# Transformer block with attention, spatial gating and product-key expert layer

A Trainium2 kernel in Tile, and a series of changes to it. Each change is traced through the code, then its result is given.

The kernel runs five token tiles of 128 rows, in the groups `G1` (two tiles) and `G2` (three), through attention, a gated branch and an expert layer. `gemm` streams weights over the sync queue, splits them into `hi` and `lo` parts and accumulates three matmuls per `k` and tile in PSUM, while the generators in `side` and `bg` are advanced between steps. `G1` gathers its expert rows. For `G2`, 384 accumulating DMAs on the Pool queue scatter the gates into a zeroed DRAM matrix `wd[ti]`, which `dense_peer` multiplies with dense activations and feeds to the `V` matmuls. Tile derives most waits; `declare_no_dep` frees the 16 scatters of one head from each other, and `rounds` with `behind` adds manual edges from one head to the next.

## The inputs

The reference program's inputs, by name, type and shape:

~~~text
x_prompt: float32 [1, 512, 2048]
x_sample: float32 [8, 16, 2048]
cache_k_swa: float32 [1, 8, 128, 2, 64]
cache_v_swa: float32 [1, 8, 128, 2, 64]
norm_mix_g: float32 [1, 2048]
w_in: float32 [1, 2048, 7424]
sgu_norm_g: float32 [1, 1024]
sgu_w_s: float32 [1, 8, 128, 128]
sgu_b_s: float32 [1, 8, 128]
attn_sinks: float32 [1, 16]
rel_bias_table: float32 [32, 16]
w_branch_attn: float32 [1, 1024, 2048]
w_branch_sgu: float32 [1, 1024, 2048]
w_out: float32 [1, 2048, 2048]
norm_ffn_g: float32 [1, 2048]
peer_w_query: float32 [1, 2048, 2048]
peer_sub_keys: float32 [1, 8, 2, 128, 128]
peer_expert_u: float32 [1, 16384, 2048]
peer_expert_v: float32 [1, 16384, 2048]
norm_final_g: float32 [2048]
~~~

## The kernel

This version passes the check below.

~~~python
import math
from contextlib import ExitStack
import concourse.bass as bass
import concourse.tile as tile
from concourse import mybir
F32 = mybir.dt.float32
F32R = mybir.dt.float32r
I32 = mybir.dt.int32
U32 = mybir.dt.uint32
AF = mybir.ActivationFunctionType
ALU = mybir.AluOpType
AX = mybir.AxisListType
PSUM = bass.MemoryType.PSUM
DRAM = bass.MemoryType.DRAM
D = 2048
KC = 16
EPS = 1e-6
NB = 14
BLK_Q, BLK_VS, BLK_U, BLK_GA, BLK_GB = 0, 2, 4, 6, 10
NEG = -1e30
SAMPLE = 4
LEAD = 16
RATE_A = 1.35
RATE_Q = 0.6
RATE_W = 1.28
RATE_C = 1.5
RATE_D = 1.5
SQ = 0.6
SW = 1.6
SA = 0.8
S1 = 0.7
N_SLOT = 10
N_EV = 3
N_LOAD = 4
N_STAGE = 6
N_W = 5
D_W = 6
D_RAW = 4
D_STAGE = 5
D_LOAD = 4
N_RAW = 4
N_ACC = 6
LOWG = -600
PLG = 2
EL = 4
SC = 2.2
SP = 1.5
SP1 = 1.5
EARLY = 8
RATE_T = 1.5
RATE_B = 1.35
RATE_G = 1.0
PLQ = 2
def body(tc, A, O):
    nc = tc.nc
    with ExitStack() as ctx:
        const = ctx.enter_context(tc.tile_pool(name="const", bufs=1))
        dr = ctx.enter_context(tc.tile_pool(name="dr", bufs=1, space=DRAM))
        mt = ctx.enter_context(tc.tile_pool(name="mt", bufs=12))
        gp = ctx.enter_context(tc.tile_pool(name="gp", bufs=1))
        pa = ctx.enter_context(tc.tile_pool(name="pa", bufs=N_ACC, space=PSUM))
        pm = ctx.enter_context(tc.tile_pool(name="pm", bufs=8 - N_ACC, space=PSUM))
        cfg = dict(s=N_SLOT, e=N_EV, b=N_LOAD, S=N_STAGE, raw=N_RAW, w=N_W)
        work = ExitStack()
        pools = {}
        def open_work(name):
            pools["wk"] = work.enter_context(tc.tile_pool(name="wk" + name, bufs=1, reuse_waits="tile"))
            pools["st"] = work.enter_context(tc.tile_pool(name="st" + name, bufs=1, reuse_waits="tile"))
        open_work("a")
        uid = [0]
        def nm(s):
            uid[0] += 1
            return f"{s}_{uid[0]}"
        def mtile(shape, dt=F32):
            return mt.tile(shape, dt, name=nm("m"), tag="m")
        def slot(shape=(128, 512), dt=F32):
            return pools["wk"].tile(list(shape), dt, name=nm("s"), tag="s", bufs=cfg["s"])
        def stage(shape=(128, 512), dt=F32):
            return pools["wk"].tile(list(shape), dt, name=nm("S"), tag="S", bufs=cfg["S"])
        def evs(shape=(128, 512)):
            return pools["wk"].tile(list(shape), F32, name=nm("e"), tag="e", bufs=cfg["e"])
        def load(src, shape=(128, 512), before=None):
            t = pools["wk"].tile(list(shape), F32, name=nm("b"), tag="b", bufs=cfg["b"])
            d = nc.sync.dma_start(t, src)
            if before:
                behind(d.ins, before)
            return t
        def acc():
            return pa.tile([128, 512], F32, name=nm("acc"), tag="acc")
        def misc(shape=(128, 512)):
            return pm.tile(list(shape), F32, name=nm("pm"), tag="pm")
        ident = const.tile([128, 128], F32, name="ident")
        nc.sync.dma_start(ident, A["ident"])
        io128 = const.tile([128, 128], F32, name="io128")
        nc.gpsimd.iota(io128, pattern=[[1, 128]], base=0, channel_multiplier=0,
                       allow_small_or_imprecise_dtypes=True)
        eps = const.tile([128, 1], F32, name="eps")
        nc.vector.memset(eps, EPS)
        io16 = const.tile([128, 16], F32, name="io16")
        nc.gpsimd.iota(io16, pattern=[[1, 16]], base=0, channel_multiplier=0,
                       allow_small_or_imprecise_dtypes=True)
        gmix = const.tile([128, KC], F32, name="gmix")
        nc.sync.dma_start(gmix, A["gmix"])
        zero = const.tile([128, 512], F32, name="zero")
        nc.gpsimd.memset(zero, 0.0)
        toff = const.tile([128, 1], F32, name="toff")
        nc.gpsimd.iota(toff, pattern=[[0, 1]], base=0, channel_multiplier=16384,
                       allow_small_or_imprecise_dtypes=True)
        kT_all = [slot() for _ in range(2)]
        for kv in range(2):
            nc.vector.memset(kT_all[kv], 0.0)
        v_all = slot((128, 4, 128))
        stats = const.tile([128, 208], F32, name="stats")
        nstat = [0]
        def stat(w=1):
            nstat[0] += w
            assert nstat[0] <= 208
            return stats[:, nstat[0] - w:nstat[0]]
        def rstd(ss, n, name):
            r = stat()
            nc.scalar.activation(r, ss, AF.Sqrt, bias=eps, scale=1.0 / n)
            nc.vector.reciprocal(r, r)
            return r
        def split(hi, lo, src, scale=None, E=None):
            if scale is None:
                mark[0] = nc.scalar.copy(hi, src).ins
                (E or nc.vector).tensor_sub(lo, src, hi.bitcast(F32))
            else:
                nc.scalar.activation(hi, src, AF.Copy, scale=scale)
                nc.vector.scalar_tensor_tensor(lo, src, scale, hi.bitcast(F32),
                                               op0=ALU.mult, op1=ALU.subtract)
        bg = []
        nlo = [0]
        deep = [False]
        pl = [0]
        mark = [None]
        def after(ins):
            if mark[0] is not None:
                tc.add_manual_dep(ins, mark[0].name, mybir.DependencyInfo(
                    mybir.DependencyClass.Sync, mybir.DependencyReason.DATA), reason="pace")
        due = [0.0]
        def tick(n):
            due[0] += n
            while due[0] >= 1.0 and bg:
                due[0] -= 1.0
                while bg:
                    try:
                        with tc.high_priority(offset=LOWG):
                            next(bg[0])
                        break
                    except StopIteration:
                        bg.pop(0)
        side = []
        steps = [S1, 0.0]
        def pump(n=None):
            steps[1] += steps[0] if n is None else n
            while steps[1] >= 1.0:
                steps[1] -= 1.0
                while side:
                    try:
                        next(side[0])
                        break
                    except StopIteration:
                        side.pop(0)
        G1, G2 = (0, SAMPLE), (1, 2, 3)
        wd = {ti: dr.tile([128, 16384], F32, name=nm("wd")) for ti in G2}
        pend = []
        owed = [0.0]
        rounds = {ti: [[]] for ti in G2}
        def behind(ins, before):
            for p in before:
                tc.add_manual_dep(ins, p.name, mybir.DependencyInfo(
                    mybir.DependencyClass.Sync, mybir.DependencyReason.DATA), reason="same element")
        def scatter_tick(n=SC):
            owed[0] = owed[0] + n if pend else 0.0
            while owed[0] >= 1.0 and pend:
                owed[0] -= 1.0
                ti, idx, g, h, k = pend.pop(0)
                d = nc.gpsimd.indirect_dma_start(
                    out=wd[ti].rearrange("t (e o) -> (t e) o", o=1),
                    out_offset=bass.IndirectOffsetOnAxis(ap=idx[:, h * 16 + k:h * 16 + k + 1], axis=0),
                    in_=g[:, h * 16 + k:h * 16 + k + 1], in_offset=None, compute_op=ALU.add)
                key = f"wd{ti}_{h}"
                if k:
                    tc.declare_no_dep(d.ins, group=key, reason="the 16 experts of a head are distinct")
                else:
                    rounds[ti].append([])
                tc.add_to_no_dep_group(key, d.ins)
                behind(d.ins, rounds[ti][-2])
                rounds[ti][-1].append(d.ins)
        def drain():
            while side:
                pump(1)
        def gemm(lhs, k0, K, src, evict, ticks=0, width=512):
            n = len(lhs)
            accs = [acc() for _ in range(n)]
            for kc in range(K // 2):
                raw = pools["st"].tile([128, 2, width], F32, name=nm("raw"), tag="raw", bufs=cfg["raw"])
                nc.sync.dma_start(raw, src[:, 2 * kc:2 * kc + 2, :])
                for kk in range(2):
                    k = 2 * kc + kk
                    hi = pools["st"].tile([128, width], F32R, name=nm("whi"), tag="whi", bufs=cfg["w"])
                    lo = pools["st"].tile([128, width], F32R, name=nm("wlo"), tag="wlo", bufs=cfg["w"])
                    nlo[0] += 1
                    m = pl[0]
                    split(hi, lo, raw[:, kk, :], E=nc.gpsimd if m and nlo[0] % m == 0 else None)
                    for i in range(n):
                        xh, xl = lhs[i][0][:, k0 + k, :], lhs[i][1][:, k0 + k, :]
                        o = accs[i][:, 0:width]
                        nc.tensor.matmul(o, xh, hi, start=(k == 0), stop=False)
                        nc.tensor.matmul(o, xh, lo, start=False, stop=False)
                        nc.tensor.matmul(o, xl, hi, start=False, stop=(k == K - 1))
                pump()
                tick(ticks / 2)
                scatter_tick()
            for i in range(n):
                evict(i, accs[i])
        bvd = dr.tile([16, 128, 384], F32, name="bvd")
        def bias_table():
            for _ in range(6):
                yield
            tab = evs((32, 16))
            nc.sync.dma_start(tab, A["table"])
            oh = evs((32, 384))
            nc.sync.dma_start(oh, A["onehot"])
            p = misc()
            nc.tensor.matmul(p[:16, :384], tab, oh, start=True, stop=True)
            bv = evs((16, 384))
            nc.vector.tensor_copy(bv, p[:16, :384])
            for r in range(0, 128, 32):
                nc.sync.dma_start(bvd[:, r:r + 32, :], bv.unsqueeze(1).to_broadcast([16, 32, 384]))
                yield
        def bias_src(g):
            return bass.AP(tensor=bvd.tensor, offset=bvd.offset + g * 128 * 384 + 127,
                           ap=[[383, 128], [8 * 128 * 384, 2], [1, 256]])
        def softmax(S, sink):
            c = const.tile([128, 8], F32, name=nm("c8"), tag="c8", bufs=8)
            mx, nmx, es, sm = c[:, 0:2], c[:, 2:4], c[:, 4:6], c[:, 6:8]
            nc.vector.tensor_reduce(mx, S, axis=AX.X, op=ALU.max)
            nc.vector.tensor_max(mx, mx, sink)
            nc.vector.tensor_scalar_mul(nmx, mx, -1.0)
            nc.vector.tensor_sub(es, sink, mx)
            yield
            nc.scalar.activation(es, es, AF.Exp)
            for kv in range(2):
                nc.scalar.activation(S[:, kv, :], S[:, kv, :], AF.Exp, bias=nmx[:, kv:kv + 1],
                                     accum_out=sm[:, kv:kv + 1])
            yield
            nc.vector.tensor_add(sm, sm, es)
            nc.vector.reciprocal(sm, sm)
            for kv in range(2):
                nc.scalar.activation(S[:, kv, :], S[:, kv, :], AF.Copy, scale=sm[:, kv:kv + 1])
            yield
        def staggered(gens):
            live = []
            gens = list(gens)
            while gens or live:
                for g in list(live):
                    if next(g, 1):
                        live.remove(g)
                if gens:
                    live.append(gens.pop(0))
                    next(live[-1])
                if live:
                    yield
        def att_prompt(ti, qT, sinks, osT):
            nk = 1 if ti == 0 else 2
            c0 = 128 * (2 - nk)
            kn = 128 * nk
            def scores(half, gg, Ss):
                S = stage((128, 2, 256))
                Ss.append(S)
                nc.sync.dma_start(S, bias_src(half * 4 + gg))
                nc.gpsimd.memset(S[0:64, :, 192:256], NEG)
                nc.gpsimd.memset(S[64:128, :, 0:64], NEG)
                ps = misc((128, 2, 256))
                for kv in range(2):
                    nc.tensor.matmul(ps[:, kv, c0:], qT[half][:, gg, :],
                                     kT_all[kv][:, ti * 128 + 128 - kn:ti * 128 + 128],
                                     start=True, stop=True)
                Sv = S[:, :, c0:]
                nc.vector.scalar_tensor_tensor(Sv, ps[:, :, c0:], 0.125, Sv, op0=ALU.mult, op1=ALU.add)
                yield from softmax(Sv, sinks[:, half * 4 + gg, :])
            for half in range(2):
                Ss = []
                yield from staggered(scores(half, gg, Ss) for gg in range(4))
                po = misc()
                for kv in range(2):
                    for kb in range(2 - nk, 2):
                        pt = misc((128, 4, 128))
                        for gg in range(4):
                            nc.tensor.transpose(pt[:, gg, :], Ss[gg][:, kv, kb * 128:kb * 128 + 128], ident)
                        PT = stage()
                        nc.scalar.copy(PT, pt.rearrange("p g t -> p (g t)"))
                        yield
                        nc.tensor.matmul(po[kv * 64:kv * 64 + 64, :],
                                         v_all[:, ti - 1 + kb, kv * 64:kv * 64 + 64], PT,
                                         start=(kb == 2 - nk), stop=(kb == 1))
                pv = po.rearrange("p (g t) -> p g t", g=4)
                split(osT[0][:, half * 4:half * 4 + 4, :], osT[1][:, half * 4:half * 4 + 4, :], pv)
                yield
        def sample_consts(vnat, out):
            vnd = dr.tile([128, 128], F32, name="vnd")
            nc.sync.dma_start(vnd, vnat)
            yield
            kc = mtile([128, 2, 8, 128])
            nc.vector.memset(kc, 0.0)
            for kv in range(2):
                nc.sync.dma_start(kc[kv * 64:kv * 64 + 64, kv], A["kcT"][kv * 64:kv * 64 + 64])
            vc = mtile([128, 8, 128])
            nc.sync.dma_start(vc, A["vc"])
            sk = stat(2)
            nc.sync.dma_start(sk, A["sinks_s"])
            bias = slot((128, 2, 144))
            for kv in range(2):
                nc.sync.dma_start(bias[:, kv, :],
                                  bass.AP(tensor=bvd.tensor, offset=bvd.offset + kv * 8 * 128 * 384 + 127,
                                          ap=[[128 * 384, 8], [383, 16], [1, 144]]))
            vn = mtile([16, 8, 128])
            nc.sync.dma_start(vn, vnd.rearrange("(b t) d -> t b d", b=8))
            out.extend((kc, vc, vn, sk, bias))
            yield
        def att_sample(qT, kTn, C, osT):
            kc, vc, vn, sk, bias = C
            def one(b):
                ps = misc((128, 2, 256))
                qb = stage((128, 8, 16))
                for half in range(2):
                    nc.vector.tensor_copy(qb[:, half * 4:half * 4 + 4, :], qT[half][:, :, b * 16:b * 16 + 16])
                qb2 = qb.rearrange("p g q -> p (g q)")
                for kv in range(2):
                    nc.tensor.matmul(ps[:, kv, 0:128], qb2, kc[:, kv, b, :], start=True, stop=True)
                    nc.tensor.matmul(ps[:, kv, 128:144], qb2, kTn[:, kv, b * 16:b * 16 + 16],
                                     start=True, stop=True)
                S = stage((128, 2, 144))
                nc.vector.scalar_tensor_tensor(S, ps[:, :, 0:144], 0.125, bias, op0=ALU.mult, op1=ALU.add)
                yield from softmax(S, sk)
                pt = misc((128, 4, 128))
                for kv in range(2):
                    nc.tensor.transpose(pt[:, kv, :], S[:, kv, 0:128], ident)
                    nc.tensor.transpose(pt[0:16, 2 + kv, :], S[:, kv, 128:144], ident)
                PT = stage((128, 4, 128))
                nc.scalar.copy(PT[:, 0:2, :], pt[:, 0:2, :])
                nc.scalar.copy(PT[0:16, 2:4, :], pt[0:16, 2:4, :])
                yield
                po = misc()
                for kv in range(2):
                    o = po[kv * 64:kv * 64 + 64, 0:128]
                    nc.tensor.matmul(o, vc[:, b, kv * 64:kv * 64 + 64], PT[:, kv, :], start=True, stop=False)
                    nc.tensor.matmul(o, vn[:, b, kv * 64:kv * 64 + 64], PT[0:16, 2 + kv, :], start=False, stop=True)
                pv = po[:, 0:128].rearrange("p (g q) -> p g q", g=8)
                split(osT[0][:, 0:8, b * 16:b * 16 + 16], osT[1][:, 0:8, b * 16:b * 16 + 16], pv)
            yield from staggered(one(b) for b in range(8))
        def sgu(ti, zd, osT):
            smp = ti == SAMPLE
            vg = []
            ss = stat(3)
            for hf in range(2):
                v = load(zd[hf])
                g = stage()
                nc.scalar.activation(g, v, AF.Gelu_apprx_tanh)
                nc.scalar.activation(v, g, AF.Square, accum_out=ss[:, hf:hf + 1])
                vg.append(g)
            nc.vector.tensor_add(ss[:, 2:3], ss[:, 0:1], ss[:, 1:2])
            r = rstd(ss[:, 2:3], 1024, "rv")
            yield
            bt = stat(8)
            nc.sync.dma_start(bt, A["bs_s" if smp else "bs"])
            for hf in range(2):
                c = slice(hf * 512, hf * 512 + 512)
                v = vg[hf]
                sgb = load(A["sgu_g"][:, c].to_broadcast([128, 512]))
                nc.vector.scalar_tensor_tensor(v, v, r, sgb, op0=ALU.mult, op1=ALU.mult)
                if smp:
                    nc.sync.dma_start(O["new_sgu"][:, c], v)
                if smp:
                    w = stage((128, 4, 128))
                    nc.vector.memset(w, 0.0)
                    for b in range(8):
                        nc.sync.dma_start(w[b * 16:b * 16 + 16, :, b * 16:b * 16 + 16],
                                          A["wsT"][0:16, hf * 4:hf * 4 + 4, 0:16])
                else:
                    w = load(A["wsT"][:, hf * 4:hf * 4 + 4, :], (128, 4, 128))
                nc.gpsimd.affine_select(w, w, pattern=[[0, 4], [1, 128]], base=0,
                                        channel_multiplier=-1, compare_op=ALU.is_ge, fill=0.0)
                u = load(zd[2 + hf])
                nc.scalar.activation(u, u, AF.Gelu_apprx_tanh)
                ps = misc((128, 4, 128))
                for j in range(4):
                    nc.tensor.matmul(ps[:, j, :], w[:, j, :], v[:, j * 128:j * 128 + 128],
                                     start=True, stop=True)
                for j in range(4):
                    cj = slice(j * 128, j * 128 + 128)
                    nc.vector.scalar_tensor_tensor(u[:, cj], ps[:, j, :], bt[:, hf * 4 + j:hf * 4 + j + 1],
                                                   u[:, cj], op0=ALU.add, op1=ALU.mult)
                yield
                pt = misc((128, 4, 128))
                for j in range(4):
                    nc.tensor.transpose(pt[:, j, :], u[:, j * 128:j * 128 + 128], ident)
                split(osT[0][:, hf * 4:hf * 4 + 4, :], osT[1][:, hf * 4:hf * 4 + 4, :], pt)
                yield
        route = {}
        ready = []
        def prep(G, xgT, r1, order):
            for i, c in order:
                if c == 0:
                    xgT.append((mtile([128, KC, 128], F32R), mtile([128, KC, 128], F32R)))
                xh, xl = xgT[i]
                k = slice(4 * c, 4 * c + 4)
                x = stage((128, 4, 128))
                nc.sync.dma_start(x, A["xT"][G[i]][:, k, :])
                (nc.gpsimd if len(G) == 3 else nc.vector).tensor_mul(
                    x, x, gmix[:, k].unsqueeze(2).to_broadcast([128, 4, 128]))
                split(xh[:, k, :], xl[:, k, :], x)
                yield
            for i, ti in enumerate(G):
                s4 = stat(5)
                for c in range(4):
                    xn = load(A["xn"][ti][:, c * 512:c * 512 + 512])
                    nc.scalar.activation(xn, xn, AF.Square, accum_out=s4[:, c:c + 1])
                nc.vector.tensor_reduce(s4[:, 4:5], s4[:, 0:4], axis=AX.X, op=ALU.add)
                r1.append(rstd(s4[:, 4:5], D, "r1"))
                yield
        sinks = const.tile([128, 8, 2], F32, name="sinks")
        nc.sync.dma_start(sinks, A["sinks"])
        def clear(n, c):
            if n == 2:
                w = wd[G2[c // 4]][:, c % 4 * 4096:c % 4 * 4096 + 4096]
                d = nc.sync.dma_start(w.rearrange("t (k e) -> t k e", k=8),
                                      zero.unsqueeze(1).to_broadcast([128, 8, 512]))
                rounds[G2[c // 4]][0].append(d.ins)
        def mix(G, xgT, r1, ticks):
            n = len(G)
            half = lambda: (lambda t: (t[:, 0], t[:, 1]))(mtile([128, 2, 8, 128], F32R))
            zd = [[dr.tile([128, 512], F32, name=nm("zd")) for _ in range(4)] for _ in G]
            gd = [[dr.tile([128, 512], F32, name=nm("gd")) for _ in range(4)] for _ in G]
            kTn, C = None, []
            if SAMPLE in G:
                kTn = slot((128, 2, 128))
                nc.vector.memset(kTn, 0.0)
            def ev_kv(i, a):
                while len(r1) < n:
                    pump(1)
                ti = G[i]
                kn = evs((128, 128))
                nc.scalar.activation(kn, a[:, 0:128], AF.Copy, scale=r1[i])
                vt = slot((128, 128)) if ti == SAMPLE else v_all[:, ti, :]
                nc.scalar.activation(vt, a[:, 128:256], AF.Copy, scale=r1[i])
                if ti == 3:
                    nc.sync.dma_start(O["new_k_p"], kn)
                    nc.sync.dma_start(O["new_v_p"], vt)
                if ti == SAMPLE:
                    nc.sync.dma_start(O["new_k_s"], kn)
                    nc.sync.dma_start(O["new_v_s"], vt)
                    side.append(sample_consts(vt, C))
                pt = misc()
                nc.tensor.transpose(pt[:, 0:128], kn, ident)
                for kv in range(2):
                    h = slice(kv * 64, kv * 64 + 64)
                    nc.scalar.copy(kTn[h, kv, :] if ti == SAMPLE else kT_all[kv][h, ti * 128:ti * 128 + 128],
                                   pt[h, 0:128])
            late_ticks, ticks = ticks, (RATE_B if ticks else 0)
            gemm(xgT, 0, KC, A["w_kv"], ev_kv, ticks, width=256)
            qT = [[slot((128, 4, 128)) for _ in range(2)] for _ in G]
            for nb in range(2):
                def ev_q(i, a):
                    qn = evs()
                    nc.scalar.activation(qn, a, AF.Copy, scale=r1[i])
                    pt = misc((128, 4, 128))
                    for j in range(4):
                        nc.tensor.transpose(pt[:, j, :], qn[:, j * 128:j * 128 + 128], ident)
                    nc.scalar.copy(qT[i][nb], pt)
                gemm(xgT, 0, KC, A["w_in"][BLK_Q + nb], ev_q, ticks)
            at = [half() for _ in G]
            for i, ti in enumerate(G):
                if ti == SAMPLE:
                    side.append(att_sample(qT[i], kTn, C, at[i]))
                else:
                    side.append(att_prompt(ti, qT[i], sinks, at[i]))
            for nb in range(4):
                def ev_z(i, a):
                    z = evs()
                    nc.scalar.activation(z, a, AF.Copy, scale=r1[i])
                    nc.sync.dma_start(zd[i][nb], z)
                gemm(xgT, 0, KC, A["w_in"][BLK_VS + nb], ev_z, ticks)
                clear(n, nb)
            ticks = late_ticks
            h1 = [stat() for _ in G]
            for i in range(n):
                nc.vector.tensor_scalar_mul(h1[i], r1[i], 0.5)
            for nb in range(4):
                def ev_gb(i, a):
                    z = evs()
                    nc.scalar.activation(z, a, AF.Tanh, scale=h1[i])
                    nc.sync.dma_start(gd[i][nb], z)
                gemm(xgT, 0, KC, A["w_in"][BLK_GB + nb], ev_gb, ticks)
                clear(n, 4 + nb)
            hs = [mtile([128, D]) for _ in G]
            for nb in range(4):
                cs = slice(nb * 512, nb * 512 + 512)
                def ev_ga(i, a):
                    nc.scalar.activation(hs[i][:, cs], a, AF.Tanh, scale=h1[i])
                gemm(xgT, 0, KC, A["w_in"][BLK_GA + nb], ev_ga, ticks)
                clear(n, 8 + nb)
            drain()
            sg = [half() for _ in G]
            for i, ti in enumerate(G):
                side.append(sgu(ti, zd[i], sg[i]))
            pace = steps[0]
            steps[0] = SP if n == 3 else SP1
            for nb in range(4):
                cs = slice(nb * 512, nb * 512 + 512)
                def ev_pa(i, a):
                    h = hs[i][:, cs]
                    nc.vector.scalar_tensor_tensor(h, h, 1.0, a, op0=ALU.add, op1=ALU.mult)
                gemm(at, 0, 8, A["w_pa"][nb], ev_pa, ticks)
            drain()
            steps[0] = pace
            if n == 2:
                side.append(first(nextg, EARLY))
            hT = [(mtile([128, KC, 128], F32R), mtile([128, KC, 128], F32R)) for _ in G]
            for nb in range(4):
                cs = slice(nb * 512, nb * 512 + 512)
                def ev_pb(i, a):
                    t = load(gd[i][nb])
                    nc.vector.scalar_tensor_tensor(t, t, 1.0, a, op0=ALU.add, op1=ALU.mult)
                    nc.vector.tensor_add(t, t, hs[i][:, cs])
                    pt = misc((128, 4, 128))
                    for j in range(4):
                        nc.tensor.transpose(pt[:, j, :], t[:, j * 128:j * 128 + 128], ident)
                    s = slice(nb * 4, nb * 4 + 4)
                    split(hT[i][0][:, s, :], hT[i][1][:, s, :], pt, scale=0.5)
                gemm(sg, 0, 8, A["w_pb"][nb], ev_pb, ticks)
            x2T = [(mtile([128, KC, 128], F32R), mtile([128, KC, 128], F32R)) for _ in G]
            x1d = [dr.tile([128, D], F32, name=nm("x1d")) for _ in G]
            xgd = [dr.tile([128, D], F32, name=nm("xgd")) for _ in G]
            s4 = [stat(5) for _ in G]
            for nb in range(4):
                cs = slice(nb * 512, nb * 512 + 512)
                gf = evs()
                nc.sync.dma_start(gf, A["gffn"][:, cs].to_broadcast([128, 512]))
                def ev_o(i, a):
                    t = load(A["xn"][G[i]][:, cs])
                    nc.vector.tensor_add(t, t, a)
                    nc.sync.dma_start(x1d[i][:, cs], t)
                    xg = evs()
                    nc.scalar.activation(xg, t, AF.Square, accum_out=s4[i][:, nb:nb + 1])
                    nc.vector.tensor_mul(xg, t, gf)
                    if n == 2:
                        nc.sync.dma_start(xgd[i][:, cs], xg)
                    pt = misc((128, 4, 128))
                    for j in range(4):
                        nc.tensor.transpose(pt[:, j, :], xg[:, j * 128:j * 128 + 128], ident)
                    s = slice(nb * 4, nb * 4 + 4)
                    split(x2T[i][0][:, s, :], x2T[i][1][:, s, :], pt)
                gemm(hT, 0, KC, A["w_out"][nb], ev_o, ticks)
            r2 = []
            for i in range(n):
                nc.vector.tensor_reduce(s4[i][:, 4:5], s4[i][:, 0:4], axis=AX.X, op=ALU.add)
                r2.append(rstd(s4[i][:, 4:5], D, "r2"))
            return x2T, r2, x1d, xgd
        def query(G, x2T, r2, x1d, xgd, ticks):
            n = len(G)
            R = [top_tiles() for _ in G]
            scs = [mtile([128, 16, 128]) for _ in G]
            if n == 2:
                for i, ti in enumerate(G):
                    route[ti] = ([], const.tile([128, 128], F32, name=nm("g")), r2[i], x1d[i], xgd[i])
                    bg.append(gather_peer(ti))
            else:
                ig = [(slot((128, 128), I32), slot((128, 128))) for _ in G]
            for nb in range(4):
                sub = load(A["subT"][:, nb * 4:nb * 4 + 4, :], (128, 4, 128))
                def ev_r(i, a):
                    q = evs()
                    nc.scalar.activation(q, a, AF.Copy, scale=r2[i])
                    pt = misc((128, 4, 128))
                    for j in range(4):
                        nc.tensor.transpose(pt[:, j, :], q[:, j * 128:j * 128 + 128], ident)
                    qt = evs((128, 4, 128))
                    nc.scalar.copy(qt, pt)
                    ps = misc((128, 4, 128))
                    for j in range(4):
                        nc.tensor.matmul(ps[:, j, :], qt[:, j, :], sub[:, j, :], start=True, stop=True)
                    sc = scs[i][:, nb * 4:nb * 4 + 4, :]
                    nc.scalar.copy(sc, ps)
                    side.append(tops(R[i], 2 * nb, sc))
                    if n == 2:
                        side.append(pair_index(R[i], G[i], nb))
                    else:
                        side.append(entries(R[i], i, ig[i], nb))
                gemm(x2T, 0, KC, A["w_q"][nb], ev_r, ticks)
            def fin():
                for i, ti in enumerate(G):
                    gates(route[ti][1], R[i][2])
                    yield
            if n == 2:
                side.append(fin())
        def top16(v, ix, s, w):
            t = stage((128, w))
            nc.vector.max(v[:, 0:8], s)
            nc.vector.max_index(ix[:, 0:8], v[:, 0:8], s)
            nc.vector.match_replace(t, v[:, 0:8], s, -3e38)
            nc.vector.max(v[:, 8:16], t)
            nc.vector.max_index(ix[:, 8:16], v[:, 8:16], t)
        def top_tiles():
            v, ix = slot((128, 384)), slot((128, 384), U32)
            return tuple(f(t) for f in (
                lambda t: t[:, 0:256].rearrange("p (h c k) -> p h c k", h=8, c=2),
                lambda t: t[:, 256:384].rearrange("p (h k) -> p h k", h=8)) for t in (v, ix))
        def tops(R, h0, sc):
            sv, si, cv, ci = R
            for h in range(2):
                for p in range(2):
                    top16(sv[:, h0 + h, p, :], si[:, h0 + h, p, :], sc[:, h * 2 + p, :], 128)
                yield
            cand = stage((128, 2, 80))
            v0, v1 = sv[:, h0:h0 + 2, 0, :], sv[:, h0:h0 + 2, 1, :]
            nc.vector.tensor_add(cand[:, :, 0:16], v1, v0[:, :, 0:1].to_broadcast([128, 2, 16]))
            nc.vector.tensor_add(cand[:, :, 16:72].rearrange("p h (a b) -> p h a b", a=7),
                                 v0[:, :, 1:8].unsqueeze(3).to_broadcast([128, 2, 7, 8]),
                                 v1[:, :, 0:8].unsqueeze(2).to_broadcast([128, 2, 7, 8]))
            nc.vector.tensor_add(cand[:, :, 72:80], v0[:, :, 8:16], v1[:, :, 0:1].to_broadcast([128, 2, 8]))
            for h in range(2):
                top16(cv[:, h0 + h, :], ci[:, h0 + h, :], cand[:, h, :], 80)
            yield
        def places(c, out):
            n = c.shape[1]
            u = stage((128, 2, n, 16), U32)
            f = stage((128, 2, n, 16))
            a, b = out[:, 0], out[:, 1]
            nc.vector.tensor_scalar(u[:, 1], c, 8.0, 0.0, op0=ALU.subtract, op1=ALU.max)
            nc.vector.tensor_single_scalar(u[:, 0], u[:, 1], 3, op=ALU.logical_shift_right)
            nc.vector.tensor_single_scalar(u[:, 1], u[:, 1], 7, op=ALU.bitwise_and)
            nc.vector.tensor_copy(out, u)
            nc.vector.tensor_copy(f[:, 0], c)
            nc.vector.scalar_tensor_tensor(f[:, 1], f[:, 0], 72.0, b, op0=ALU.is_ge, op1=ALU.mult)
            nc.vector.tensor_add(a, a, f[:, 1])
            nc.vector.tensor_sub(b, b, f[:, 1])
            nc.vector.tensor_scalar_min(f[:, 1], f[:, 0], 8.0)
            nc.vector.scalar_tensor_tensor(f[:, 1], f[:, 0], 16.0, f[:, 1], op0=ALU.is_lt, op1=ALU.mult)
            nc.vector.tensor_add(b, b, f[:, 1])
        def lookup(o, pos, table):
            t = stage((128, 2, 16, 16))
            nc.vector.tensor_tensor(t, pos.unsqueeze(3).to_broadcast([128, 2, 16, 16]),
                                    io16[:, None, None, :].to_broadcast([128, 2, 16, 16]), op=ALU.is_equal)
            nc.vector.tensor_mul(t, t, table.unsqueeze(2).to_broadcast([128, 2, 16, 16]))
            nc.vector.tensor_reduce(o, t, axis=AX.X, op=ALU.add)
        def pair(R, q):
            sv, si, cv, ci = R
            hs = slice(2 * q, 2 * q + 2)
            f = stage((128, 6, 2, 16))
            places(ci[:, hs], f[:, 0:2])
            nc.vector.tensor_copy(f[:, 2:4], si[:, hs].rearrange("p h c k -> p c h k"))
            for p in range(2):
                lookup(f[:, 4 + p], f[:, p], f[:, 2 + p])
            return f
        def pair_index(R, ti, q):
            f = pair(R, q)
            idx = const.tile([128, 32], I32, name=nm("idx"))
            nc.vector.scalar_tensor_tensor(idx.rearrange("p (h k) -> p h k", h=2), f[:, 4], 128.0, f[:, 5],
                                           op0=ALU.mult, op1=ALU.add)
            route[ti][0].append(idx)
            yield
        def entries(R, i, ig, q):
            f = pair(R, q)
            c = slice(32 * q, 32 * q + 32)
            nc.vector.scalar_tensor_tensor(f[:, 5], f[:, 4], 128.0, f[:, 5], op0=ALU.mult, op1=ALU.add)
            nc.vector.tensor_scalar(ig[0][:, c].rearrange("p (h k) -> p h k", h=2), f[:, 5], toff, None, op0=ALU.add)
            yield
            gates(ig[1][:, c], R[2][:, 2 * q:2 * q + 2])
            ready.append((G2[i], *ig))
            if len(ready) == 3:
                for h in (2 * q, 2 * q + 1):
                    pend.extend((*r, h, k) for r in ready for k in range(16))
                ready.clear()
            yield
        def gates(g, cv):
            n = cv.shape[1]
            gv = g.rearrange("p (h k) -> p h k", h=n)
            nc.vector.tensor_sub(gv, cv, cv[:, :, 0:1].to_broadcast([128, n, 16]))
            nc.scalar.activation(g, g, AF.Exp)
            gs = stat(n)
            nc.vector.tensor_reduce(gs, gv, axis=AX.X, op=ALU.add)
            nc.vector.reciprocal(gs, gs)
            nc.vector.tensor_mul(gv, gv, gs.unsqueeze(2).to_broadcast([128, n, 16]))
        def finish(ti, y, j):
            ss = stat()
            nc.scalar.activation(j, y, AF.Square, accum_out=ss)
            r = rstd(ss, D, "r3")
            nc.sync.dma_start(j, A["gfin"].to_broadcast([128, D]))
            nc.vector.scalar_tensor_tensor(y, y, r, j, op0=ALU.mult, op1=ALU.mult)
            nc.sync.dma_start(O["y"][ti], y)
        def gather_peer(ti):
            idx, g, r2, x1d, xgd = route[ti]
            def gbuf():
                if deep[0]:
                    return mtile([128, D])
                return gp.tile([128, D], F32, name=nm("gb"), tag="gb", bufs=3)
            xg = gp.tile([128, D], F32, name=nm("xa"), tag="xa", bufs=1)
            nc.sync.dma_start(xg, xgd)
            dots = gp.tile([128, 128], F32, name=nm("dots"), tag="dots")
            def dot(j, t):
                q = nc.vector.scalar_tensor_tensor(t, t, 1.0, xg, op0=ALU.mult, op1=ALU.mult,
                                                   accum_out=dots[:, j:j + 1])
                after(q.ins)
            def acc_v(j, t):
                q = nc.vector.scalar_tensor_tensor(y, t, hw[:, j:j + 1], y, op0=ALU.mult, op1=ALU.add)
                after(q.ins)
            def rows(src, use):
                held = []
                for j in range(128):
                    while len(idx) * 32 <= j:
                        yield
                    t = gbuf()
                    d = nc.gpsimd.indirect_dma_start(out=t, out_offset=None, in_=src,
                                                     in_offset=bass.IndirectOffsetOnAxis(ap=idx[j // 32][:, j % 32:j % 32 + 1], axis=0))
                    after(d.ins)
                    held.append((j, t))
                    if len(held) == 3:
                        use(*held.pop(0))
                    yield
                for p in held:
                    use(*p)
            yield from rows(A["U"], dot)
            hw = gp.tile([128, 128], F32, name=nm("hw"), tag="hw")
            nc.scalar.activation(hw, dots, AF.Gelu_apprx_tanh, scale=r2)
            nc.vector.tensor_mul(hw, hw, g)
            y = gp.tile([128, D], F32, name=nm("xa"), tag="xa", bufs=1)
            nc.sync.dma_start(y, x1d)
            yield from rows(A["V"], acc_v)
            finish(ti, y, gbuf())
        def dense_peer(G, x2T, r2, x1d):
            n = len(G)
            ad = [[dr.tile([128, 512], F32, name=nm("ad")) for _ in G] for _ in range(LEAD)]
            if True:
                y = {}
                HT = {}
                def h_step(s, i, a):
                    b, hf = divmod(s, 2)
                    if (b, i) not in HT:
                        HT[b, i] = mtile([128, 2, 8, 128], F32R)
                    w = load(wd[G[i]][:, s * 512:s * 512 + 512], before=rounds[G[i]][-1])
                    assert len(rounds[G[i]]) == 9 and not pend
                    nc.vector.tensor_mul(w, w, a)
                    yield
                    pt = misc((128, 4, 128))
                    for j in range(4):
                        nc.tensor.transpose(pt[:, j, :], w[:, j * 128:j * 128 + 128], ident)
                    sl = slice(4 * hf, 4 * hf + 4)
                    split(HT[b, i][:, 0, sl, :], HT[b, i][:, 1, sl, :], pt)
                    yield
                def abuf():
                    return stage()
                def U(s, ticks):
                    def ev(i, ps):
                        a = abuf()
                        nc.scalar.activation(a, ps, AF.Gelu_apprx_tanh, scale=r2[i])
                        if s < LEAD:
                            nc.sync.dma_start(ad[s][i], a)
                        else:
                            side.append(h_step(s, i, a))
                    gemm(x2T, 0, KC, A["UT"][s], ev, ticks)
                def late(s):
                    for i in range(n):
                        a = load(ad[s][i])
                        yield from h_step(s, i, a)
                def V(b, nb, ticks):
                    def ev(i, ps):
                        x1 = y.get((i, nb))
                        if b == 0:
                            x1 = load(x1d[i][:, nb * 512:nb * 512 + 512])
                            y[i, nb] = slot()
                        nc.vector.tensor_add(y[i, nb], x1, ps)
                        if b == 15:
                            t = y[i, nb]
                            nc.scalar.activation(stage(), t, AF.Square, accum_out=s4[i][:, nb:nb + 1])
                            if i == 0:
                                gf[nb] = load(A["gfin"][:, nb * 512:nb * 512 + 512].to_broadcast([128, 512]))
                            nc.vector.tensor_mul(t, t, gf[nb])
                    gemm([(HT[b, i][:, 0], HT[b, i][:, 1]) for i in range(n)], 0, 8, A["VP"][b, nb], ev, ticks)
                s4 = [stat(5) for _ in G]
                gf = {}
                steps[0] = SW
                pl[0] = 0
                for s in range(LEAD):
                    if s == LEAD - EL:
                        drain()
                        scatter_tick(len(pend))
                        side.extend([late(0), late(1)])
                    U(s, RATE_W)
                drain()
                pl[0] = 0
                work.close()
                cfg.update(s=12, S=D_STAGE, b=D_LOAD, raw=D_RAW, w=D_W)
                open_work("d")
                steps[0] = 1.0
                for b in range(16):
                    if b < LEAD // 2 - 1:
                        side.append(late(2 * b + 2))
                        side.append(late(2 * b + 3))
                    for nb in range(4):
                        s = 2 * b + 2 + nb // 2
                        if nb % 2 == 0 and LEAD <= s < 32:
                            U(s, RATE_D)
                            deep[0] = s == 31
                        V(b, nb, RATE_T if deep[0] else RATE_C if b < LEAD // 2 - 1 else RATE_D)
                    drain()
                r = []
                for i in range(n):
                    nc.vector.tensor_reduce(s4[i][:, 4:5], s4[i][:, 0:4], axis=AX.X, op=ALU.add)
                    r.append(rstd(s4[i][:, 4:5], D, "r3"))
                for c in range(4):
                    cs = slice(c * 512, c * 512 + 512)
                    for i, ti in enumerate(G):
                        t = y[i, c]
                        if (c * n + i) % 3 == 0:
                            nc.scalar.activation(t, t, AF.Copy, scale=r[i])
                        else:
                            nc.vector.tensor_scalar_mul(t, t, r[i])
                        nc.sync.dma_start(O["y"][ti][:, cs], t)
        x1a, r1a, x1b, r1b = [], [], [], []
        start = prep(G1, x1a, r1a, [(i, c) for c in range(4) for i in range(2)])
        for _ in range(8):
            next(start)
        side.extend([start, bias_table()])
        nextg = prep(G2, x1b, r1b, [(i, c) for i in range(3) for c in range(4)])
        def first(g, k):
            for _ in range(k):
                next(g)
                yield
        x2T, r2, x1d, xgd = mix(G1, x1a, r1a, 0)
        side.append(first(nextg, 12 - EARLY))
        pl[0] = PLG
        query(G1, x2T, r2, x1d, xgd, RATE_G)
        side.insert(0, nextg)
        steps[0] = SA
        pl[0] = 0
        x2T, r2, x1d, xgd = mix(G2, x1b, r1b, RATE_A)
        steps[0] = SQ
        pl[0] = PLQ
        query(G2, x2T, r2, x1d, xgd, RATE_Q)
        dense_peer(G2, x2T, r2, x1d)
        tick(1000)
        work.close()
def _bucket_onehot():
    import jax.numpy as jnp
    import numpy as np
    rel = jnp.arange(384, dtype=jnp.int32) - 255
    half, max_exact = 16, 8
    ret = jnp.where(rel > 0, half, 0)
    n = jnp.abs(rel)
    nf = jnp.maximum(n, 1).astype(jnp.float32)
    large = max_exact + (jnp.log(nf / max_exact) / math.log(128 / max_exact) * (half - max_exact)).astype(jnp.int32)
    large = jnp.minimum(large, half - 1)
    b = np.asarray(ret + jnp.where(n < max_exact, n, large))
    oh = np.zeros((32, 384), np.float32)
    oh[b, np.arange(384)] = 1.0
    return oh
def _pack(w, nblk=None):
    import numpy as np
    K, N = w.shape
    return np.ascontiguousarray(w.reshape(K // 128, 128, N // 512, 512).transpose(2, 1, 0, 3))
def _layouts(inp):
    import numpy as np
    f = {k: np.asarray(v) for k, v in inp.items()}
    x = np.concatenate([f["x_prompt"].reshape(4, 128, D), f["x_sample"].reshape(1, 128, D)])
    a = {"xn": x, "xT": x.reshape(5, 128, KC, 128).transpose(0, 3, 2, 1)}
    w = f["w_in"][0]
    q, k, v, u, vs, ga, gb = np.split(w, [1024, 1152, 1280, 2304, 3328, 5376], axis=1)
    q = q.reshape(D, 2, 8, 64).transpose(0, 2, 1, 3).reshape(D, 1024)
    a["w_in"] = _pack(np.concatenate([q, vs, u, ga, gb], axis=1))
    a["w_kv"] = np.concatenate([k, v], axis=1).reshape(KC, 128, 256).transpose(1, 0, 2)
    a["w_pa"] = _pack(f["w_branch_attn"][0].reshape(2, 8, 64, D).transpose(1, 0, 2, 3).reshape(1024, D))
    a["w_pb"] = _pack(f["w_branch_sgu"][0])
    a["w_out"] = _pack(f["w_out"][0])
    a["w_q"] = _pack(f["peer_w_query"][0])
    a["subT"] = f["peer_sub_keys"][0].reshape(16, 128, 128).transpose(2, 0, 1)
    a["wsT"] = f["sgu_w_s"][0].transpose(2, 0, 1)
    bs = f["sgu_b_s"][0]
    a["bs"] = bs.T
    a["bs_s"] = np.tile(bs[:, :16].T, (8, 1))
    sk = f["attn_sinks"][0].reshape(2, 8)
    a["sinks"] = np.broadcast_to(sk.T, (128, 8, 2))
    a["sinks_s"] = np.repeat(sk.T, 16, axis=0)
    a["kcT"] = f["cache_k_swa"][0].reshape(8, 128, 128).transpose(2, 0, 1)
    a["vc"] = f["cache_v_swa"][0].reshape(8, 128, 128).transpose(1, 0, 2)
    a["gmix"] = f["norm_mix_g"][0].reshape(KC, 128).T
    a["sgu_g"] = f["sgu_norm_g"]
    a["gffn"] = f["norm_ffn_g"]
    a["gfin"] = f["norm_final_g"].reshape(1, D)
    a["table"] = f["rel_bias_table"]
    a["U"] = f["peer_expert_u"][0]
    a["V"] = f["peer_expert_v"][0]
    a["UT"] = _pack(a["U"].T)
    a["VP"] = a["V"].reshape(16, 8, 128, 4, 512).transpose(0, 3, 2, 1, 4)
    a["ident"] = np.eye(128, dtype=np.float32)
    a["onehot"] = _bucket_onehot()
    return {k: np.ascontiguousarray(v) for k, v in a.items()}
_OUT = {"y": (5, 128, D), "new_k_p": (128, 128), "new_v_p": (128, 128),
        "new_k_s": (128, 128), "new_v_s": (128, 128), "new_sgu": (128, 1024)}
def kernel(**inputs):
    import numpy as np
    import concourse.bacc as bacc
    from concourse.bass_utils import run_bass_kernel_spmd
    a = _layouts(inputs)
    nc = bacc.Bacc("TRN2", target_bir_lowering=False, num_devices=1,
                   dynamic_dma_scratch_size=4096)
    A = {k: nc.dram_tensor("in_" + k, v.shape, mybir.dt.from_np(v.dtype), kind="ExternalInput").ap()
         for k, v in a.items()}
    O = {k: nc.dram_tensor("out_" + k, s, F32, kind="ExternalOutput").ap() for k, s in _OUT.items()}
    with tile.TileContext(nc) as tc:
        body(tc, A, O)
    r = run_bass_kernel_spmd(nc, [{"in_" + k: v for k, v in a.items()}], core_ids=[0]).results[0]
    y = r["out_y"]
    return (y[:4].reshape(1, 512, D), y[4].reshape(8, 16, D),
            r["out_new_k_p"].reshape(1, 1, 128, 2, 64), r["out_new_v_p"].reshape(1, 1, 128, 2, 64),
            r["out_new_k_s"].reshape(1, 8, 16, 2, 64), r["out_new_v_s"].reshape(1, 8, 16, 2, 64),
            r["out_new_sgu"].reshape(1, 8, 16, 1024))
~~~

## The check

Each version is built for the chip and then run in the instruction-level simulator with its race detector on. The run must end, and the outputs must be finite and agree with the reference within bounds. A version can fail by a data race (a PSUM bank conflict among them), a semaphore race, a deadlock, NaN or inf, wrong values, a read of memory that it has not written, or a refusal by the build. The simulator fills memory that was never written with NaN and refuses most reads of bytes that still belong to an earlier tile. Tile gives a tile its slot at its first write; tiles of one tag take their slots in the order in which the code first writes them, while other ready work may be reordered; a deadlock over slots is found when the kernel is built.

## Change 1, to the kernel above

~~~diff
--- before.py
+++ after.py
@@ -22,7 +22,7 @@
 LEAD = 16
 RATE_A = 1.35
 RATE_Q = 0.6
-RATE_W = 1.28
+RATE_W = 1.2
 RATE_C = 1.5
 RATE_D = 1.5
 SQ = 0.6
@@ -79,11 +79,9 @@
             return pools["wk"].tile(list(shape), dt, name=nm("S"), tag="S", bufs=cfg["S"])
         def evs(shape=(128, 512)):
             return pools["wk"].tile(list(shape), F32, name=nm("e"), tag="e", bufs=cfg["e"])
-        def load(src, shape=(128, 512), before=None):
+        def load(src, shape=(128, 512)):
             t = pools["wk"].tile(list(shape), F32, name=nm("b"), tag="b", bufs=cfg["b"])
-            d = nc.sync.dma_start(t, src)
-            if before:
-                behind(d.ins, before)
+            nc.sync.dma_start(t, src)
             return t
         def acc():
             return pa.tile([128, 512], F32, name=nm("acc"), tag="acc")
@@ -166,11 +164,6 @@
         wd = {ti: dr.tile([128, 16384], F32, name=nm("wd")) for ti in G2}
         pend = []
         owed = [0.0]
-        rounds = {ti: [[]] for ti in G2}
-        def behind(ins, before):
-            for p in before:
-                tc.add_manual_dep(ins, p.name, mybir.DependencyInfo(
-                    mybir.DependencyClass.Sync, mybir.DependencyReason.DATA), reason="same element")
         def scatter_tick(n=SC):
             owed[0] = owed[0] + n if pend else 0.0
             while owed[0] >= 1.0 and pend:
@@ -183,11 +176,7 @@
                 key = f"wd{ti}_{h}"
                 if k:
                     tc.declare_no_dep(d.ins, group=key, reason="the 16 experts of a head are distinct")
-                else:
-                    rounds[ti].append([])
                 tc.add_to_no_dep_group(key, d.ins)
-                behind(d.ins, rounds[ti][-2])
-                rounds[ti][-1].append(d.ins)
         def drain():
             while side:
                 pump(1)
@@ -426,9 +415,8 @@
         def clear(n, c):
             if n == 2:
                 w = wd[G2[c // 4]][:, c % 4 * 4096:c % 4 * 4096 + 4096]
-                d = nc.sync.dma_start(w.rearrange("t (k e) -> t k e", k=8),
-                                      zero.unsqueeze(1).to_broadcast([128, 8, 512]))
-                rounds[G2[c // 4]][0].append(d.ins)
+                nc.sync.dma_start(w.rearrange("t (k e) -> t k e", k=8),
+                                  zero.unsqueeze(1).to_broadcast([128, 8, 512]))
         def mix(G, xgT, r1, ticks):
             n = len(G)
             half = lambda: (lambda t: (t[:, 0], t[:, 1]))(mtile([128, 2, 8, 128], F32R))
@@ -740,8 +728,7 @@
                     b, hf = divmod(s, 2)
                     if (b, i) not in HT:
                         HT[b, i] = mtile([128, 2, 8, 128], F32R)
-                    w = load(wd[G[i]][:, s * 512:s * 512 + 512], before=rounds[G[i]][-1])
-                    assert len(rounds[G[i]]) == 9 and not pend
+                    w = load(wd[G[i]][:, s * 512:s * 512 + 512])
                     nc.vector.tensor_mul(w, w, a)
                     yield
                     pt = misc((128, 4, 128))
~~~

The change removes `rounds`, `behind` and the `before` argument of `load`, so the clears, scatters and loads of `wd` keep only Tile's own dependencies, drops the assert in `h_step`, and lowers `RATE_W` to 1.2. Two things are to be checked: whether each head's scatters into `wd[ti]` wait for all 16 of the previous head, and whether `h_step`'s load of `wd` waits for every scatter.

Each scatter names the whole of `wd[ti]` in `out=`, and `compute_op=ALU.add` reads an element and writes it later. A head's `k = 0` carries no declaration, so its edge to the previous head stays, and it becomes the whole-tensor writer that the next access meets. For `k = 1` to 15 `declare_no_dep` removes the edges to that head's earlier scatters, and no `behind` remains. While `k = 0` of head 1 waits, `k = 1` to 15 of head 1 are ready work and can go out with scatters of head 0 in flight. Two heads can pick one expert for one token. The Trainium skill, "DMA: Bandwidth & Descriptors", states that one queue does not order two DMAs and that overlapping accumulates lose an addition. This is a race on `wd[ti]`.

The load is in no group. `drain()` and `scatter_tick(len(pend))` still precede `late(0)`, so all 384 scatters are written first. The load waits for head 7, and each `k = 0` for the head before. That place holds; the race is between heads.

Verdict: it fails with a data race.

Result: the version failed with a data race.

~~~text
RaceCondition: Single-core race (core 0)
READ(wd_6_100) without proper synchronization with prior op WRITE(wd_6_100) that updates DMASW4_49 to 736, but this READ only waited on DMASW4_49 >= 720. Both are SDMA packets (numbered per (queue, engine) ring, over the whole run, in the order their producers registered them): prior is packet #364 on SWDGE queue 0 (qPoolDynamic) engine 1; current is packet #368 on SWDGE queue 0 (qPoolDynamic) engine 1: same ring (engine 1), but no packet from #364 up to (not including) #368 carries DMB, and a bit on the later packet itself orders nothing before it. Remedy: DMB on the earlier packet (or one be [cut]
[cut]
~~~

## Change 2, to the kernel above

This one passes the check and is taken as given; a later change starts from it.

~~~diff
--- before.py
+++ after.py
@@ -22,7 +22,7 @@
 LEAD = 16
 RATE_A = 1.35
 RATE_Q = 0.6
-RATE_W = 1.28
+RATE_W = 1.2
 RATE_C = 1.5
 RATE_D = 1.5
 SQ = 0.6
@@ -426,9 +426,8 @@
         def clear(n, c):
             if n == 2:
                 w = wd[G2[c // 4]][:, c % 4 * 4096:c % 4 * 4096 + 4096]
-                d = nc.sync.dma_start(w.rearrange("t (k e) -> t k e", k=8),
-                                      zero.unsqueeze(1).to_broadcast([128, 8, 512]))
-                rounds[G2[c // 4]][0].append(d.ins)
+                nc.sync.dma_start(w.rearrange("t (k e) -> t k e", k=8),
+                                  zero.unsqueeze(1).to_broadcast([128, 8, 512]))
         def mix(G, xgT, r1, ticks):
             n = len(G)
             half = lambda: (lambda t: (t[:, 0], t[:, 1]))(mtile([128, 2, 8, 128], F32R))
~~~

## Change 3, to the kernel above

~~~diff
--- before.py
+++ after.py
@@ -22,7 +22,7 @@
 LEAD = 16
 RATE_A = 1.35
 RATE_Q = 0.6
-RATE_W = 1.28
+RATE_W = 1.2
 RATE_C = 1.5
 RATE_D = 1.5
 SQ = 0.6
@@ -740,8 +740,7 @@
                     b, hf = divmod(s, 2)
                     if (b, i) not in HT:
                         HT[b, i] = mtile([128, 2, 8, 128], F32R)
-                    w = load(wd[G[i]][:, s * 512:s * 512 + 512], before=rounds[G[i]][-1])
-                    assert len(rounds[G[i]]) == 9 and not pend
+                    w = load(wd[G[i]][:, s * 512:s * 512 + 512])
                     nc.vector.tensor_mul(w, w, a)
                     yield
                     pt = misc((128, 4, 128))
~~~

The change loads `wd` in `h_step` without the manual edges to the scatters in `rounds[G[i]][-1]`, removes the assert beside that load, and lowers `RATE_W` to 1.2. Two things are to be checked: whether `pend` is empty before the first load of `wd` is written, and whether that load waits for all 16 scatters of the last head through Tile's own tracking.

`entries` puts 16 tuples per head and tile into `pend`: 3 × 8 × 16 = 384. At `s == LEAD - EL`, which is 12, `drain()` runs every generator in `side` to its end, so all 384 have been added. `scatter_tick(len(pend))` then raises `owed[0]` by the number left and pops them all. Only after that does `side.extend([late(0), late(1)])` make the first `h_step` available, since `U(s)` with `s < LEAD` writes to `ad`. `pend` is empty before the first load of `wd`.

Each scatter names the whole of `wd[ti]` as its output, and the load reads 512 of its columns, a read after write that no declaration covers. The 16 scatters of head 7 have no edges among themselves, and the load likely waits for all 16. Each of these still has manual edges to the 16 in `rounds[ti][-2]`, and so on down to head 0 and the four clears. The removed assert held anyway. `RATE_W` moves `bg` steps in the first loop from 81.92 to 16 × 8 × 0.6 = 76.8; the later ticks and `tick(1000)` run the rest.

Verdict: it passes the check.

Result: the version passed the check.

## Change 4, to the kernel above

~~~diff
--- before.py
+++ after.py
@@ -19,10 +19,10 @@
 BLK_Q, BLK_VS, BLK_U, BLK_GA, BLK_GB = 0, 2, 4, 6, 10
 NEG = -1e30
 SAMPLE = 4
-LEAD = 16
+LEAD = 12
 RATE_A = 1.35
 RATE_Q = 0.6
-RATE_W = 1.28
+RATE_W = 1.2
 RATE_C = 1.5
 RATE_D = 1.5
 SQ = 0.6
@@ -40,6 +40,7 @@
 D_LOAD = 4
 N_RAW = 4
 N_ACC = 6
+ACT_OH = 2
 LOWG = -600
 PLG = 2
 EL = 4
~~~

The change lowers `LEAD` from 16 to 12 and `RATE_W` from 1.28 to 1.2, and adds a constant `ACT_OH` that no printed line reads. Two things are to be checked: whether both halves of every `HT[b, i]` are written, by `late` or by `U`, before `V(b, nb)` reads them, and whether all scatters are issued before `late(0)` starts at `s == LEAD - EL`.

`HT[b, i]` takes half `hf` from `h_step(s, i, a)` with `b, hf = divmod(s, 2)`. `ad` now has 12 rows, written by `U(0)` to `U(11)`. `late(0)` and `late(1)` fill `HT[0, i]` and are drained before the second loop. With `LEAD // 2 - 1` equal to 5, `b = 0` to 4 append `late(2)` to `late(11)`, which fill `HT[1, i]` to `HT[5, i]`. `U(s)` needs `12 <= s < 32` with `s = 2 * b + 2 + nb // 2`, so `b = 5` to 14 run `U(12)` to `U(31)` and fill `HT[6, i]` to `HT[15, i]`. Every one of the 32 halves is written once, and the `drain()` closing each `b` puts both halves of `HT[b + 1, i]` before `V(b + 1, nb)`.

`late(0)` now starts at `s == 8`. Just before, `drain()` ends every `entries` generator and `scatter_tick(len(pend))` pops whatever remains of the 384 scatters. Eight heads make `len(rounds[G[i]])` 9, so the assert holds and each load waits on `rounds[G[i]][-1]`.

Verdict: it passes the check.

Result: the version passed the check.

## Change 5, on top of change 2

~~~diff
--- before.py
+++ after.py
@@ -79,11 +79,9 @@
             return pools["wk"].tile(list(shape), dt, name=nm("S"), tag="S", bufs=cfg["S"])
         def evs(shape=(128, 512)):
             return pools["wk"].tile(list(shape), F32, name=nm("e"), tag="e", bufs=cfg["e"])
-        def load(src, shape=(128, 512), before=None):
+        def load(src, shape=(128, 512)):
             t = pools["wk"].tile(list(shape), F32, name=nm("b"), tag="b", bufs=cfg["b"])
-            d = nc.sync.dma_start(t, src)
-            if before:
-                behind(d.ins, before)
+            nc.sync.dma_start(t, src)
             return t
         def acc():
             return pa.tile([128, 512], F32, name=nm("acc"), tag="acc")
@@ -166,11 +164,6 @@
         wd = {ti: dr.tile([128, 16384], F32, name=nm("wd")) for ti in G2}
         pend = []
         owed = [0.0]
-        rounds = {ti: [[]] for ti in G2}
-        def behind(ins, before):
-            for p in before:
-                tc.add_manual_dep(ins, p.name, mybir.DependencyInfo(
-                    mybir.DependencyClass.Sync, mybir.DependencyReason.DATA), reason="same element")
         def scatter_tick(n=SC):
             owed[0] = owed[0] + n if pend else 0.0
             while owed[0] >= 1.0 and pend:
@@ -183,11 +176,7 @@
                 key = f"wd{ti}_{h}"
                 if k:
                     tc.declare_no_dep(d.ins, group=key, reason="the 16 experts of a head are distinct")
-                else:
-                    rounds[ti].append([])
                 tc.add_to_no_dep_group(key, d.ins)
-                behind(d.ins, rounds[ti][-2])
-                rounds[ti][-1].append(d.ins)
         def drain():
             while side:
                 pump(1)
@@ -739,8 +728,7 @@
                     b, hf = divmod(s, 2)
                     if (b, i) not in HT:
                         HT[b, i] = mtile([128, 2, 8, 128], F32R)
-                    w = load(wd[G[i]][:, s * 512:s * 512 + 512], before=rounds[G[i]][-1])
-                    assert len(rounds[G[i]]) == 9 and not pend
+                    w = load(wd[G[i]][:, s * 512:s * 512 + 512])
                     nc.vector.tensor_mul(w, w, a)
                     yield
                     pt = misc((128, 4, 128))
@@ -784,8 +772,6 @@
                 pl[0] = 0
                 for s in range(LEAD):
                     if s == LEAD - EL:
-                        drain()
-                        scatter_tick(len(pend))
                         side.extend([late(0), late(1)])
                     U(s, RATE_W)
                 drain()
@@ -818,6 +804,7 @@
                         else:
                             nc.vector.tensor_scalar_mul(t, t, r[i])
                         nc.sync.dma_start(O["y"][ti][:, cs], t)
+        G1, G2 = (0, SAMPLE), (1, 2, 3)
         x1a, r1a, x1b, r1b = [], [], [], []
         start = prep(G1, x1a, r1a, [(i, c) for c in range(4) for i in range(2)])
         for _ in range(8):
@@ -903,8 +890,7 @@
     import concourse.bacc as bacc
     from concourse.bass_utils import run_bass_kernel_spmd
     a = _layouts(inputs)
-    nc = bacc.Bacc("TRN2", target_bir_lowering=False, num_devices=1,
-                   dynamic_dma_scratch_size=4096)
+    nc = bacc.Bacc("TRN2", target_bir_lowering=False, num_devices=1)
     A = {k: nc.dram_tensor("in_" + k, v.shape, mybir.dt.from_np(v.dtype), kind="ExternalInput").ap()
          for k, v in a.items()}
     O = {k: nc.dram_tensor("out_" + k, s, F32, kind="ExternalOutput").ap() for k, s in _OUT.items()}
~~~

The change removes `rounds`, `behind`, the assert and the flush of `side` and `pend` before `late(0)`, repeats the assignment of `G1, G2`, and leaves `dynamic_dma_scratch_size` at its default. Two things are to be checked: whether every scatter into `wd` is issued and complete before `h_step` loads `wd`, and whether the SBUF pools fit beside the default DMA scratch.

384 scatters pass through `pend`, which begins to fill as `query(G2)` ends. The 12 `U` calls before `late(0)` make 96 calls of `scatter_tick` at 2.2, at most about 211 scatters. The flush that the version it starts from had is gone, so `h_step` loads `wd` with scatters still unwritten, and without `behind` two heads can race. This place is broken, but only once the kernel runs.

Per partition, `mt` takes 12 × 8 = 96 KiB. `gp` takes 33: three `gb` and one `xa` of 8, with `dots` and `hw` at 0.5 each. `wka` takes 46: 10 + 6 + 3 + 4 tiles of 2. `const` takes about 6.3. Together that is about 181.3 KiB. The Trainium skill, "SBUF — State Buffer", gives 224 KiB less a 16 KiB DMA scratch, about 208, where `dynamic_dma_scratch_size=4096` had reserved 4. Some 26.7 KiB remain for `sta`, which needs 36: four `raw` of 4 and five each of `whi` and `wlo` of 2. The pool does not fit, and the build stops before anything runs.

Verdict: the build refuses it.

Result: the version was refused by the build.

~~~text
ValueError: Not enough space for pool "sta" with 36 kb per partition, max_allocated=0 in MemoryType.SB. There was 26.53125 kb per partition left
  Pool allocated at kernel.py:68
  line 898, in kernel: body(tc, A, O)
  line 56, in body: with ExitStack() as ctx:
~~~
